# A change to a kernel

A Trainium2 kernel in raw Bass. Each change is traced through the code before it is run; then its result is given, and at the end why.

## The inputs

From the reference program:

~~~python
D_MODEL = 1024
BATCH = 1
SEQ = 256
DEPTH = 2
N_MEM = 256
DN_HEADS = 4
DN_DK = 128
DN_DV = 128
DN_CONV = 4
DN_CHUNK = 64
SWA_HEADS = 8
SWA_KV_HEADS = 2
SWA_DH = 64
WINDOW = 128
XA_HEADS = 4
XA_DH = 128
D_FF = 2816
N_BRANCH = 3
BRANCH_W = 512
DEEPNORM_ALPHA = (2 * DEPTH) ** 0.25
DEEPNORM_BETA = (8 * DEPTH) ** -0.25
LN_EPS = 1e-5
RMS_EPS = 1e-6
NEG_INF = -1e30
IN_SPLITS = (DN_HEADS * DN_DK, DN_HEADS * DN_DK, DN_HEADS * DN_DV, DN_HEADS, DN_HEADS,
             DN_HEADS * DN_DV, SWA_HEADS * SWA_DH, SWA_KV_HEADS * SWA_DH, SWA_KV_HEADS * SWA_DH,
             XA_HEADS * XA_DH, N_BRANCH * D_MODEL)
D_IN = sum(IN_SPLITS)
VALUE_SEGMENTS = (2, 8)
GROUP_WIDTH = D_MODEL // 4
N_GROUPS = 5
MIX_WIDTH = N_GROUPS * GROUP_WIDTH
POOL_WINDOWS = (2, 4, 8, 16)
POOL_CH = GROUP_WIDTH // len(POOL_WINDOWS)
CONV_WIDTH = 31
SHORT_CONV_WIDTH = 3
DIFF_HEADS = 4
DIFF_HEAD_DIM = GROUP_WIDTH // (2 * DIFF_HEADS)
MEM_HEADS = 4
Q_BLOCK = 128
PEER_HEADS = 8
def setup_inputs(seed=0):
    out = dict(first_inputs(seed))
    for name, value in second_inputs(seed + 1).items():
        if name != "x":
            out[name + "_2"] = value
    return out
def setup_inputs(seed=0):
    import zlib
    import numpy as np
    out = dict(_drawn_inputs(seed))
    spreads = {}
    factors = {'mem': 4.434,
     'mem_ln_g': 8.0,
     'mem_ln_b': 8.0,
     'dn_a_log': 2.8,
     'dn_norm_w': 8.0,
     'swa_sinks': 8.0,
     'w_mem_kv': 3.291,
     'conv_ln_g_2': 5.393,
     'conv_ln_b_2': 5.619,
     'diff_qk_norm_2': 5.92,
     'diff_subln_2': 6.026,
     'mem_norm_2': 4.252,
     'mem_qk_norm_2': 4.002,
     'group_norm_2': 2.775,
     'norm_ffn_2': 7.8}
    for name, (base, spread) in spreads.items():
        noise = np.random.default_rng([zlib.crc32(name.encode()), seed]).standard_normal(out[name].shape)
        drawn = base * np.exp(spread * noise) if base else spread * noise
        out[name] = __import__('jax').numpy.asarray(drawn.astype(out[name].dtype))
    for name, factor in factors.items():
        out[name] = (out[name] * factor).astype(out[name].dtype)
    return out
~~~

## The kernel

This version passes the check below. Parts that the changes do not touch are left out, as marked.

~~~python
import math
from contextlib import ExitStack
import numpy as np
import concourse.bass as bass
from concourse import mybir
F32 = mybir.dt.float32
U32 = mybir.dt.uint32
ALU = mybir.AluOpType
ACT = mybir.ActivationFunctionType
AX = mybir.AxisListType
P = 128
D = 1024
KC = D // P
T = 256
TT = T // P
DEPTH = 2
# ... lines 17 to 19 left out
CHUNK = 64
SW_HEADS = 8
SW_DH = 64
# ... lines 23 to 26 left out
BLOCKS = 16
SLAB = BLOCKS * P
RING = 3
# ... lines 30 to 38 left out
WIN_AT = MEM_AT + MEM_SLABS
# ... lines 40 to 42 left out
SLABS = FFN2_AT + GU_SLABS + DOWN_SLABS
REVS = SLABS // RING
TAIL = SLABS % RING
SKIP = (RING - TAIL) % RING
# ... lines 47 to 62 left out
    def __init__(self, sem, per_layer, before=0):
        self.sem, self.per_layer, self.before = sem, per_layer, before
    def at(self, layer, n):
        return layer * self.per_layer + (self.before + n)
class Steps:
    def __init__(self, eng, sem):
        self.eng, self.sem, self.n = eng, sem, 0
    def restart(self):
        self.eng.sem_clear(self.sem)
        self.n = 0
    def did(self, instruction):
        instruction.then_inc(self.sem, 1)
        self.n += 1
    def join(self):
        self.eng.wait_ge(self.sem, self.n)
# ... lines 78 to 83 left out
def first_block(nc, x, x_in, stream, wba, params, memT, mem_ln, consts):
    used = []
    with ExitStack() as ctx:
        def sb(name, *shape):
            return ctx.enter_context(nc.sbuf_tensor(name, [P, *shape], F32))
# ... lines 89 to 91 left out
        def sig(name, per_layer, before=0):
            return Signal(sem(name), per_layer, before)
        bank = [ctx.enter_context(nc.psum_tensor(f"bank{i}", [P, 512], F32)) for i in range(8)]
# ... lines 95 to 103 left out
        arena = sb("arena", 24 * T)
# ... lines 105 to 112 left out
        eps = sb("eps", 2)
# ... lines 114 to 149 left out
        def c_(name, n=P):
            return cst[:, CONST_AT[name]:CONST_AT[name] + n]
# ... lines 152 to 154 left out
        slab_done = sig("slab_done", SLABS + SKIP, RING)
# ... lines 156 to 189 left out
        tok_done = sig("tok_done", 4)
        tok_ready = sig("tok_ready", 4)
# ... lines 192 to 256 left out
        def _(pe):
# ... lines 258 to 279 left out
            def ffn(l, f, at):
                whole = GU_SLABS // RING
                with pe.Fori(0, whole) as i:
                    pe.wait_ge(x_ready.sem, x_ready.at(l, 2 * f * KC))
                    for jj in range(RING):
                        slot = slab_loaded[jj]
# ... lines 286 to 313 left out
            with pe.Fori(0, DEPTH) as l:
# ... lines 315 to 337 left out
                def project(w):
                    weights = slab(l, WIN_AT + w)
# ... lines 340 to 560 left out
        def _(act):
# ... lines 562 to 587 left out
            with act.Fori(0, DEPTH) as l:
# ... lines 589 to 650 left out
                for i in range(4):
                    act.wait_ge(l2_done.sem, l2_done.at(l, i + 1))
                    fn(sq[:, 2 * i:2 * i + 2, :].rearrange("p c t -> p (c t)"), bank[3 + i][:, :], ACT.Sqrt,
                       bias=eps[:, 1:2]).then_inc(l2_std.sem, 1)
# ... lines 655 to 659 left out
                for kv in range(2):
                    rows = slice(kv * SW_DH, (kv + 1) * SW_DH)
# ... lines 662 to 685 left out
                for h in range(HEADS):
                    act.wait_ge(xa_max.sem, xa_max.at(l, h + 1))
                    for qt in range(TT):
                        n = 2 * h + qt
                        fn(prob[:, n * T:n * T + T], bank[ATT[h]][:, qt * T:qt * T + T], ACT.Exp,
                           bias=sm[:, 1, n:n + 1], scale=P ** -0.5,
                           accum_out=sm[:, 2, n:n + 1]).then_inc(xa_exp.sem, 1)
# ... lines 693 to 710 left out
                for h in range(SW_HEADS):
                    for qt in range(TT):
                        a, b = (0, P) if qt == 0 else (P, 3 * P)
                        n = SW_HEADS * qt + h
                        part = prob[:, h * 3 * P + a:h * 3 * P + b]
                        fn(part, part, ACT.Exp, bias=sm[:, 1, n:n + 1],
                           accum_out=sm[:, 2, n:n + 1]).then_inc(sw_exp.sem, 1)
                fn(sm[:, 5, :], sm[:, 4, :], ACT.Exp).then_inc(sw_exp.sem, 1)
                for i in range(2):
                    act.wait_ge(o_ms.sem, o_ms.at(l, i + 1))
                    fn(Y[:, i].rearrange("p h c -> p (h c)"), bank[3 + i][:, :], ACT.Sqrt,
                       bias=eps[:, 1:2]).then_inc(o_std.sem, 1)
# ... lines 723 to 739 left out
        def _(dve):
            v = nc.vector
            step = Steps(dve, dve_step)
            def norm_center(l, n):
                dve.wait_ge(ln_mean.sem, ln_mean.at(l, n + 1))
                for half in range(2):
                    part = y[:, 4 * half:4 * half + 4, :]
# ... lines 747 to 755 left out
            def residual(l, n, pair, b):
                part = slice(2 * pair, 2 * pair + 2)
# ... lines 758 to 795 left out
            with dve.Fori(0, DEPTH) as l:
# ... lines 797 to 839 left out
                    last = v.tensor_tensor(bdiag[:, tt], heads("ident"), row(0, tt), ALU.mult)
# ... lines 841 to 843 left out
                for t in range(3 * HEADS):
# ... lines 845 to 848 left out
                    src, acc = pad[:, w % 3, t % 2, :], conv[:, t % 2, :]
# ... lines 850 to 921 left out
                    step.did(v.tensor_tensor(Y[:, tt], heads("ident"), lt[:, tt], ALU.subtract))
                    dve.wait_ge(lq_done.sem, lq_done.at(l, tt + 1))
                    v.tensor_tensor(X[:, tt], heads("ident"), bank[3 + tt][:, :].rearrange("p (h c) -> p h c", h=HEADS),
                                    ALU.subtract).then_inc(xy_ready.sem, 1)
# ... lines 926 to 948 left out
                def new_values(n):
# ... lines 950 to 952 left out
                    rows = slice(half * CHUNK, P)
# ... lines 954 to 1037 left out
                for pair in range(OUT_SLABS):
                    dve.wait_ge(slab_done.sem, slab_done.at(l, OUT_AT + pair + 1))
# ... lines 1040 to 1047 left out
GT = GROUP // P
N_GROUPS = 5
EPS2 = 1e-6
POOL_EDGE = 8
# ... lines 1052 to 1056 left out
PEER_HEADS, KEYS, TOPK = 8, 128, 16
EXPERTS = KEYS * KEYS
S_MEMK, S_MEMV, S_DQ, S_DK, S_UM, S_DV, S_GATE, S_CONV, S_POOL, S_H, S_BG, S_CG = range(12)
MIX_USES = 12
S_OUT = 12
OUT2_BLOCKS = N_GROUPS * GT * KC
S_KEYS = S_OUT + OUT2_BLOCKS // BLOCKS
S_WQ = S_KEYS + 1
# ... lines 1065 to 1072 stand in the diff
POOL_RCOUNT = ALIBI + DF_HEADS * TT * T
IND32 = POOL_RCOUNT + GT * T
# ... lines 1075 to 1086 left out
M_GROUP = _cols(N_GROUPS * GT)
M_LAM, M_1LAM, M_BASE = (_cols(1) for _ in range(3))
# ... lines 1089 to 1095 stand in the diff
        def sem(name):
            return ctx.enter_context(nc.semaphore("b_" + name))
        def sig(name, per_layer, before=0):
            return Signal(sem(name), per_layer, before)
        bank = [ctx.enter_context(nc.psum_tensor(f"pbank{i}", [P, 512], F32)) for i in range(8)]
# ... lines 1101 to 1104 left out
        xn = sb("xn", KC, T)
        memh = sb("memh", KC, T)
        qall = sb("qall", PEER_HEADS, 2, T)
        flat_q = qall[:, :, :, :].rearrange("p h j t -> p (h j t)")
        memg = flat_q[:, 0:8 * T].rearrange("p (c t) -> p c t", t=T)
        qk = flat_q[:, 8 * T:16 * T].rearrange("p (n t) -> p n t", t=GT * T)
        sq = sb("sq2", KC, T)
# ... lines 1112 to 1147 stand in the diff
        masked = sb("masked", TOPK * TOPK)
        top = sb("top", 2, TOPK)
        topi = sb("topi", 2, TOPK, dt=U32)
        cand = sb("cand", TOPK, TOPK)
        best = sb("best", TT, TOPK)
        besti = sb("besti", TOPK, dt=U32)
# ... lines 1154 to 1167 stand in the diff
        prm_loaded = sig("prm_loaded", 16)
        slab_loaded = [sig(f"slab_loaded{k}", 16 * len(range(k, SLABS2, RING2))) for k in range(RING2)]
        slab_done = sig("slab_done", SLABS2 + SKIP2, RING2)
# ... lines 1171 to 1173 left out
        xn_ready = sig("xn_ready", 2 * KC, KC)
# ... lines 1175 to 1217 left out
        cat_ready = sig("cat_ready", N_GROUPS * GT)
        out_done = sig("out_done", 3)
        x_mixed = sig("x_mixed", 4)
# ... lines 1221 to 1239 stand in the diff
        stored = sem("stored")
        zeroed = sem("zeroed")
# ... lines 1242 to 1247 left out
        def _(sp):
            sp.sem_inc(slab_done.sem, RING2)
            sp.dma_start(cst[:, :], consts).then_inc(in_loaded, 16)
            sp.dma_start(memh[:, :, :], mem2T).then_inc(in_loaded, 16)
            whole = SLABS2 // RING2
            with sp.Fori(0, DEPTH) as l:
                with sp.Fori(0, whole) as rev:
                    for k in range(RING2):
                        sp.wait_ge(slab_done.sem, l * slab_done.per_layer + rev * RING2 + (k + 1))
                        sp.dma_start(ring[:, k].rearrange("p b n -> p (b n)"),
                                     stream[l * SLABS2 + rev * RING2 + k]).then_inc(slab_loaded[k].sem, 16)
                for k in range(SLABS2 % RING2):
# ... lines 1260 to 1268 stand in the diff
            tr = nc.tensor.transpose
            def slab(l, s):
# ... lines 1271 to 1284 left out
            def by_token(out_, w, lhs):
                for tt in range(TT):
                    for k in range(KC):
                        last = mm(out_[:, tt * GROUP:tt * GROUP + GROUP], lhs[:, k, tt * P:tt * P + P],
# ... lines 1289 to 1295 stand in the diff
                def project(u):
                    w = slab(l, u)
# ... lines 1298 to 1301 left out
                    last.then_inc(slab_done.sem, 1)
# ... lines 1303 to 1306 left out
                pe.wait_ge(xn_ready.sem, xn_ready.at(l, KC))
# ... lines 1308 to 1400 left out
                for pair in range(KC // 2):
                    if pair == BANKS:
                        pe.wait_ge(x_mixed.sem, x_mixed.at(l, 1))
                    for half in range(2):
                        for k in range(N_GROUPS * GT):
# ... lines 1406 to 1412 left out
                            if n % BLOCKS == 0:
                                last.then_inc(slab_done.sem, 1)
                    if pair < KC // 2 - 1:
# ... lines 1416 to 1471 stand in the diff
            step = Steps(act, act_step)
            def squares(l, n, src, ready=None):
# ... lines 1474 to 1478 left out
            def root(l, n):
                act.wait_ge(rms_done.sem, rms_done.at(l, n + 1))
                fn(std[:, :], stat[:, 0:T], ACT.Sqrt, bias=eps[:, 0:1]).then_inc(rms_std.sem, 1)
# ... lines 1482 to 1485 left out
            with act.Fori(0, DEPTH) as l:
                step.restart()
                act.wait_ge(x_done.sem, x_done.at(l, 0))
                act.dma_start(prm[:, :], params[l]).then_inc(prm_loaded.sem, 16)
# ... lines 1490 to 1492 left out
                act.wait_ge(xn_ready.sem, xn_ready.at(l, 0))
# ... lines 1494 to 1497 left out
                def projected(u):
                    act.wait_ge(slab_done.sem, slab_done.at(l, u + 1))
# ... lines 1500 to 1518 left out
                for i in range(4):
                    act.wait_ge(qk_ms.sem, qk_ms.at(l, i + 1))
                    fn(sq[:, 2 * i:2 * i + 2, :].rearrange("p c t -> p (c t)"), bank[3 + i][:, :], ACT.Sqrt,
                       bias=eps[:, 0:1]).then_inc(qk_std.sem, 1)
# ... lines 1523 to 1530 left out
                for n in range(16):
                    fn(ds[:, n, :], ds[:, n, :], ACT.Exp, bias=sm[:, 1, n:n + 1],
                       accum_out=sm[:, 2, n:n + 1]).then_inc(ds_exp.sem, 1)
# ... lines 1534 to 1544 left out
                for h in range(DF_HEADS):
                    act.wait_ge(dt_done.sem, dt_done.at(l, h + 1))
                    fn(dT[:, 4 * h:4 * h + 4, :].rearrange("p b q -> p (b q)"), bank[3 + h][:, :],
                       ACT.Copy).then_inc(dt_copied.sem, 1)
                act.wait_ge(do_done.sem, do_done.at(l, 1))
                fn(sq[:, 0:2, :].rearrange("p c t -> p (c t)"), bank[1][:, :], ACT.Square).then_inc(do_sq.sem, 1)
                fn(cat[:, 4:6, :].rearrange("p c t -> p (c t)"), bank[1][:, :], ACT.Copy).then_inc(do_copied.sem, 1)
                for h in range(MA_HEADS):
                    act.wait_ge(mt_done.sem, mt_done.at(l, h + 1))
                    fn(mT[:, 4 * h:4 * h + 4, :].rearrange("p b q -> p (b q)"), bank[3 + h][:, :],
                       ACT.Copy).then_inc(mt_copied.sem, 1)
                act.wait_ge(ccentered.sem, ccentered.at(l, 1))
                fn(csq[:, :, :], cv[:, :, :], ACT.Square).then_inc(csq_ready.sem, 1)
                act.wait_ge(cvar_done.sem, cvar_done.at(l, 1))
                fn(std[:, :], stat[:, T:2 * T], ACT.Sqrt, bias=eps[:, 0:1]).then_inc(cstd.sem, 1)
                act.wait_ge(do_ms.sem, do_ms.at(l, 1))
                fn(sq[:, 2:4, :].rearrange("p c t -> p (c t)"), bank[3][:, :], ACT.Sqrt,
                   bias=eps[:, 0:1]).then_inc(do_std.sem, 1)
                act.wait_ge(mo_done.sem, mo_done.at(l, 1))
                fn(cat[:, 8:10, :].rearrange("p c t -> p (c t)"), bank[2][:, :], ACT.Copy).then_inc(cat_act.sem, 1)
                for i in range(GT):
                    act.wait_ge(cscaled.sem, cscaled.at(l, i + 1))
                    fn(cv[:, i, :], cv[:, i, :], ACT.Silu, bias=prm[:, M_CB + i:M_CB + i + 1]).then_inc(csilu.sem, 1)
                act.wait_ge(pw_done.sem, pw_done.at(l, 1))
                fn(cat[:, 2:4, :].rearrange("p c t -> p (c t)"), bank[0][:, :], ACT.Copy).then_inc(cat_act.sem, 1)
                act.wait_ge(cat_act.sem, cat_act.at(l, 3))
                act.wait_ge(cat_dve.sem, cat_dve.at(l, 2))
                fn(arena[:, 0:N_GROUPS * GT * T], cat[:, :, :].rearrange("p c t -> p (c t)"), ACT.Square).then_inc(cat_sq.sem, 1)
                for k in range(3):
                    act.wait_ge(cat_ms.sem, cat_ms.at(l, k + 1))
                    n = min(2, N_GROUPS - 2 * k) * T
                    at = (N_GROUPS * GT + 2 * k) * T
                    fn(arena[:, at:at + n], bank[4 + k][:, 0:n], ACT.Sqrt, bias=eps[:, 0:1]).then_inc(cat_std.sem, 1)
                squares(l, 1, x, x_mixed)
                root(l, 1)
# ... lines 1580 to 1624 stand in the diff
            step = Steps(dve, dve_step)
            stt = v.scalar_tensor_tensor
# ... lines 1627 to 1630 left out
            def normed(l, n, gains):
                over_root(l, n)
                for c in range(KC):
# ... lines 1634 to 1640 stand in the diff
                v.memset(zero[:], 0.0)
            v.memset(eps[:, 1:2], 0.0)
            v.memset(eps[:, 0:1], EPS2).then_inc(zeroed, 1)
            over_root(0, -1)
            for c in range(KC):
                v.tensor_tensor(memh[:, c, :], memh[:, c, :], rstd[:, :], ALU.mult).then_inc(xn_ready.sem, 1)
            with dve.Fori(0, DEPTH) as l:
# ... lines 1648 to 1670 left out
                dve.wait_ge(slab_done.sem, slab_done.at(l, S_CONV + 1))
# ... lines 1672 to 1766 left out
                for pair in range(KC // 2):
                    if pair < KC // 2 - 1:
                        dve.wait_ge(out_done.sem, out_done.at(l, pair + 1))
                    else:
                        dve.wait_ge(slab_done.sem, slab_done.at(l, S_KEYS))
                    v.tensor_tensor(x[:, 2 * pair:2 * pair + 2, :], x[:, 2 * pair:2 * pair + 2, :],
                                    bank[pair % BANKS][:, :].rearrange("p (c t) -> p c t", c=2),
                                    ALU.add).then_inc(x_mixed.sem, 1)
                normed(l, 1, M_FFN)
                def top16(src, width, mask, val, pos):
# ... lines 1777 to 1786 left out
                        step.did(v.max(val[i][:, 8:16], mask[i]))
                    step.join()
# ... lines 1789 to 1795 stand in the diff
                        dve.sem_inc(sc_read.sem, 1)
                    halves = [scores[:, 0:KEYS], scores[:, KEYS:2 * KEYS]]
                    top16(halves, KEYS, [masked[:, 0:KEYS], masked[:, KEYS:2 * KEYS]], [top[:, 0, :], top[:, 1, :]],
                          [topi[:, 0, :], topi[:, 1, :]])
                    step.did(v.tensor_tensor(cand[:, :, :], top[:, 0, :].unsqueeze(2).broadcast_to([P, TOPK, TOPK]),
# ... lines 1801 to 1807 stand in the diff
                    step.join()
                    iota = cst[:, IOTA16:IOTA16 + TOPK].unsqueeze(1).unsqueeze(1).broadcast_to([P, 2, TOPK, TOPK])
                    step.did(v.tensor_tensor(hot[:, :, :, :], digit[:, :, :].unsqueeze(3).broadcast_to([P, 2, TOPK, TOPK]), iota,
                                             ALU.is_equal))
                    step.join()
                    step.did(v.tensor_tensor(hot[:, :, :, :], hot[:, :, :, :],
                                             topi[:, :, :].unsqueeze(2).broadcast_to([P, 2, TOPK, TOPK]), ALU.mult))
                    step.join()
                    step.did(v.tensor_reduce(pick[:, :, :], hot[:, :, :, :], AX.X, ALU.add))
# ... lines 1817 to 1880 stand in the diff
                W = POOL_EDGE + T + POOL_EDGE
                src = stream_free[S_POOL % BANKS]
                pool.wait_ge(src.sem, src.at(l, S_POOL // BANKS + 1))
                s2, s4, s8 = psum2[:, 0], psum2[:, 1], psum2[:, 2]
# ... lines 1885 to 1893 left out
                for parts, i, s in ((slice(0, half), 0, s2), (slice(half, P), 0, s4), (slice(0, half), 1, s8), (slice(half, P), 1, s2)):
                    at = POOL_RCOUNT + i * T
                    step.did(g.tensor_tensor(pooled[parts, i, :], s[parts, i, POOL_EDGE:POOL_EDGE + T], cst[parts, at:at + T], ALU.mult))
                step.join()
                g.tensor_tensor(pooled[:, :, :], pooled[:, :, :], pp[:, :, POOL_EDGE:POOL_EDGE + T], ALU.subtract).then_inc(pool_ready.sem, 1)
# ... lines 1899 to 1939 stand in the diff
def by_partition(v):
    return np.asarray(v).reshape(-1, P).T
def sw_order(offset=0):
    return np.concatenate([offset + h * SW_DH + np.arange(SW_DH) for i in range(4) for h in (i, i + 4)])
# ... lines 1944 to 1949 left out
        for at, name in ((FFN1_AT, "ffn1"), (FFN2_AT, "ffn2")):
# ... lines 1951 to 1974 left out
        out.append(np.concatenate(cols, axis=1))
# ... lines 1976 to 1987 left out
    return np.concatenate([np.asarray(m[n], np.float32) for n in CONSTS] + [(s < CHUNK).astype(np.float32),
                                                                          (s >= CHUNK).astype(np.float32)], axis=1)
# ... lines 1990 to 2006 left out
        at = {S_POOL: 0, S_CONV: 256, S_GATE: 512, S_DQ: 768, S_DK: 1024, S_H: 1536, S_BG: 1792, S_CG: 2048, S_UM: 2304}
# ... lines 2008 to 2022 left out
        for at, name in ((M_NORM, "norm_mix_2"), (M_MEM, "mem_norm_2"), (M_FFN, "norm_ffn_2"), (M_PSCALE, "pool_scale_2"),
                         (M_CG, "conv_ln_g_2"), (M_CB, "conv_ln_b_2"), (M_GROUP, "group_norm_2")):
            cols = by_partition(a[name][l])
            o[:, at:at + cols.shape[1]] = cols
        for at, name, taps in ((M_DW, "conv_dw_2", TAPS), (M_SW, "sconv_w_2", S_TAPS)):
            o[:, at:at + GT * taps] = np.asarray(a[name][l]).reshape(taps, GT, P).transpose(2, 1, 0).reshape(P, GT * taps)
        for at, g in ((M_DQ, a["diff_qk_norm_2"][l][0]), (M_DK, a["diff_qk_norm_2"][l][1]), (M_SUB, a["diff_subln_2"][l]),
                      (M_MQ, a["mem_qk_norm_2"][l][0]), (M_MK, a["mem_qk_norm_2"][l][1])):
# ... lines 2031 to 2041 left out
def shape_constants_2():
# ... lines 2043 to 2049 left out
        half = [np.minimum(t + w // 2, T) - np.maximum(t - w // 2, 0) for w in (2 << (2 * i), 4 << (2 * i))]
        cols.append(1.0 / np.repeat(np.stack(half), P // 2, axis=0))
    cols += [s // 32 == np.arange(4)[None, :], s // 64 == np.arange(2)[None, :], np.broadcast_to(np.arange(TOPK), (P, TOPK))]
    return np.concatenate([np.asarray(m, np.float32) for m in cols], axis=1)
def second_arrays(a):
    return {
# ... lines 2056 to 2067 stand in the diff
    from concourse.bass_utils import run_bass_kernel_spmd as _run
    arrays = {n: np.ascontiguousarray(m) for n, m in {**first_arrays(a), **second_arrays(a)}.items()}
# ... lines 2070 to 2075 left out
~~~

## The check

Each version is built for the chip and then run in the instruction-level simulator with its race detector on. The run must end, and the outputs must be finite and agree with the reference within bounds. A version can fail by a data race, a semaphore race, a deadlock, NaN or inf, wrong values, a read of memory that it has not written, or a refusal by the build. The simulator fills memory that was never written with NaN and refuses most reads of bytes that still belong to an earlier tile. The race detector takes semaphore waits and drains, with what follows from them, as order. Queue order serves between TensorE's matmuls and transposes, except in the row-tile case below; on another engine it does not order a compute instruction's write after an earlier compute instruction's read, whatever the distance. It also counts as data races, when nothing orders them, two engines on one PSUM bank and 32-partition quadrant, reads included; two matmuls from different row tiles of one tiling mode into one bank and quadrant; and two Pool instructions in which different Q7 cores both read or both write the same 16 partitions, the cores being counted from each operand's start partition. A wait on an engine's compute instruction covers its earlier compute instructions. Most reads of SBUF or PSUM bytes last written under another tensor's name are refused, padding included.

## Change 1, to the kernel above

~~~diff
--- before.py
+++ after.py
@@ -1065,8 +1065,11 @@
 SLABS2 = S_WQ + PEER_HEADS
 RING2 = 4
 SKIP2 = (RING2 - SLABS2 % RING2) % RING2
-ROWS = 4
 PER_HEAD = TT * TOPK
+GATHERS = PEER_HEADS * PER_HEAD
+SLOTS = 8
+DIAGS = 4
+WQ_AT = {2 + 5 * j: 2 + j for j in range(PEER_HEADS - 2)}
 C2 = ["ident", "mean_d", "mean_group", "mean32", "mean64"]
 C2_AT = {name: P * i for i, name in enumerate(C2)}
 ALIBI = P * len(C2)
@@ -1089,7 +1092,7 @@
 M_LP = _cols(4 * DF_DH)
 M_POOLW, M_PW = _cols(GT * P), _cols(GT * GT * P)
 M_COLS = _AT
-def second_block(nc, x, stream, params, mem2T, consts, peer_u, peer_v, out):
+def second_block(nc, x, stream, params, mem2T, consts, peer_uv, out):
     with ExitStack() as ctx:
         def sb(name, *shape, dt=F32):
             return ctx.enter_context(nc.sbuf_tensor(name, [P, *shape], dt))
@@ -1112,36 +1115,31 @@
         std = sb("std2", T)
         rstd = sb("rstd2", T)
         eps = sb("eps2", 2)
-        arena = sb("arena2", 48 * T)
+        edged = GT * (POOL_EDGE + T + POOL_EDGE)
+        arena = sb("arena2", 68 * T + 3 * edged)
         ds = arena[:, 0:16 * T].rearrange("p (n k) -> p n k", k=T)
         pm = arena[:, 16 * T:24 * T].rearrange("p (n k) -> p n k", k=T)
         dT = arena[:, 24 * T:32 * T].rearrange("p (b q) -> p b q", q=P)
         mT = arena[:, 32 * T:40 * T].rearrange("p (b q) -> p b q", q=P)
         kz = arena[:, 40 * T:48 * T].rearrange("p (n k) -> p n k", k=T)
-        u_rows = arena[:, 0:16 * T].rearrange("p (s d) -> p s d", d=D)
-        v_rows = arena[:, 16 * T:32 * T].rearrange("p (s d) -> p s d", d=D)
-        tok = arena[:, 32 * T:40 * T].rearrange("p (t d) -> p t d", d=D)
+        cat = arena[:, 48 * T:58 * T].rearrange("p (c t) -> p c t", t=T)
+        sh, sbg, csq, cv = (arena[:, n * T:(n + GT) * T].rearrange("p (a t) -> p a t", t=T) for n in (58, 60, 62, 64))
+        sg = arena[:, 66 * T:68 * T]
+        psum2 = arena[:, 68 * T:68 * T + 3 * edged].rearrange("p (n a t) -> p n a t", n=3, a=GT)
+        rows = arena[:, 0:64 * T].rearrange("p (s d) -> p s d", d=2 * D)
+        tok = arena[:, 64 * T:72 * T].rearrange("p (t d) -> p t d", d=D)
         acc = tok
+        diag = sb("diag", DIAGS, P)
         mkz = sb("mkz", 4, T)
         dvz = sb("dvz", TT, DF_HEADS, P)
         mvz = sb("mvz", TT, MA_HEADS, P)
         pp = sb("pp", GT, POOL_EDGE + T + POOL_EDGE)
-        psum2 = sb("psum2", 3, GT, POOL_EDGE + T + POOL_EDGE)
         pooled = sb("pooled", GT, T)
-        sg = sb("sg", GT * T)
         cpad = sb("cpad", GT, TAPS - 1 + T)
-        cv = sb("cv", GT, T)
-        csq = sb("csq", GT, T)
         spad = sb("spad", GT, S_TAPS - 1 + T)
-        sh = sb("sh", GT, T)
-        sbg = sb("sbg", GT, T)
-        scv = sg[:, :].rearrange("p (a t) -> p a t", a=GT)
-        cat = sb("cat", N_GROUPS * GT, T)
-        diag = [arena[:, 40 * T:48 * T].rearrange("p (k n) -> p k n", n=P),
-                cat[:, 0:8, :].rearrange("p c t -> p (c t)").rearrange("p (k n) -> p k n", n=P)]
+        scv = sg.rearrange("p (a t) -> p a t", a=GT)
         sm = sb("sm2", 8, 16)
         lam = sb("lam", 8)
-        qcur = sb("qcur", 2, T)
         subk = sq[:, :, :].rearrange("p c t -> p (c t)")
         junk = sb("junk", 2 * DF_DH)
         scores = sb("scores", 2 * KEYS)
@@ -1154,14 +1152,11 @@
         digit = sb("digit", 2, TOPK, dt=U32)
         hot = sb("hot", 2, TOPK, TOPK)
         pick = sb("pick", 2, TOPK)
-        idx_next = sb("idx_next", TT, TOPK, dt=U32)
-        idx_u = sb("idx_u", 2, TT, TOPK, dt=U32)
-        idx_v = sb("idx_v", 2, TT, TOPK, dt=U32)
-        soft = sb("soft", TT, TOPK)
-        gate = sb("gate", TT, TOPK)
-        gsum = sb("gsum", TT, 3)
+        idx = sb("idx", 2, TT, TOPK, dt=U32)
+        soft = sb("soft", 2, TT, TOPK)
+        gate = sb("gate", 2, TT, TOPK)
+        gsum = sb("gsum", 2, TT, 3)
         dots = sb("dots", TT, TOPK)
-        wgt = sb("wgt", TT, TOPK)
         def c_(name):
             return cst[:, C2_AT[name]:C2_AT[name] + P]
         in_loaded = sem("in_loaded")
@@ -1221,19 +1216,16 @@
         tok_done = sig("tok_done", 4)
         tok_ready = sig("tok_ready", 4)
         wq_copied = sig("wq_copied", PEER_HEADS)
-        qcur_ready = sig("qcur_ready", PEER_HEADS)
-        sc_done = sig("sc_done", PEER_HEADS, 1)
+        sc_done = sig("sc_done", PEER_HEADS)
         sc_read = sig("sc_read", PEER_HEADS, 1)
         best_ready = sig("best_ready", TT * PEER_HEADS)
         gate_exp = sig("gate_exp", TT * PEER_HEADS)
         idx_ready = sig("idx_ready", TT * PEER_HEADS)
-        idx_taken = sig("idx_taken", PEER_HEADS, 1)
-        u_loaded = [sig(f"u_loaded{k}", 16 * PEER_HEADS * PER_HEAD // ROWS) for k in range(ROWS)]
-        v_loaded = [sig(f"v_loaded{k}", 16 * PEER_HEADS * PER_HEAD // ROWS) for k in range(ROWS)]
-        u_used = sig("u_used", PEER_HEADS * PER_HEAD, ROWS)
-        v_used = sig("v_used", PEER_HEADS * PER_HEAD, PER_HEAD)
-        diag_ready = sig("diag_ready", TT * PEER_HEADS)
-        gelu_ready = sig("gelu_ready", TT * PEER_HEADS)
+        row_loaded = [sig(f"row_loaded{k}", 16 * GATHERS // SLOTS) for k in range(SLOTS)]
+        u_used = sig("u_used", GATHERS)
+        gelu_ready = sig("gelu_ready", GATHERS // 2)
+        diag_ready = sig("diag_ready", GATHERS)
+        v_used = sig("v_used", GATHERS, SLOTS)
         acc_ready = sig("acc_ready", 4)
         accT_done = sig("accT_done", 4)
         x_done = sig("x_done", 4, 1)
@@ -1260,9 +1252,10 @@
                     sp.wait_ge(slab_done.sem, l * slab_done.per_layer + (whole * RING2 + k + 1))
                     sp.dma_start(ring[:, k].rearrange("p b n -> p (b n)"),
                                  stream[l * SLABS2 + (whole * RING2 + k)]).then_inc(slab_loaded[k].sem, 16)
-            sp.wait_ge(x_done.sem, x_done.at(DEPTH - 1, 4))
-            sp.dma_start(out, x[:, :, :]).then_inc(stored, 16)
-            sp.wait_ge(stored, 16)
+            for tt in range(TT):
+                sp.wait_ge(x_done.sem, x_done.at(DEPTH - 1, 2 * tt + 2))
+                sp.dma_start(out[:, :, tt * P:tt * P + P], x[:, :, tt * P:tt * P + P]).then_inc(stored, 16)
+            sp.wait_ge(stored, 16 * TT)
         @block.tensor
         def _(pe):
             mm = nc.tensor.matmul
@@ -1289,7 +1282,6 @@
                                   w[:, 2 * k:2 * k + 2, :].rearrange("p b n -> p (b n)"),
                                   start=(k == 0), stop=(k == KC - 1))
                 return last
-            pe.sem_inc(sc_done.sem, 1)
             pe.wait_ge(in_loaded, 32)
             mean_squares(0, -1)
             with pe.Fori(0, DEPTH) as l:
@@ -1416,56 +1408,53 @@
                         last.then_inc(out_done.sem, 1)
                 mean_squares(l, 1)
                 def score(h):
-                    pe.wait_ge(tok_ready.sem, tok_ready.at(l, 4))
-                    pe.wait_ge(qcur_ready.sem, l * qcur_ready.per_layer + h + 1)
-                    pe.wait_ge(sc_read.sem, l * sc_read.per_layer + h + sc_read.before)
+                    pe.wait_ge(wq_copied.sem, wq_copied.at(l, h + 1))
+                    pe.wait_ge(sc_read.sem, sc_read.at(l, h))
                     for tt in range(TT):
                         for j in range(2):
-                            last = mm(bank[3][:, (2 * tt + j) * P:(2 * tt + j) * P + P], qcur[:, j, tt * P:tt * P + P],
-                                      subk[:, bass.ds(h * (2 * KEYS) + j * KEYS, KEYS)], start=True, stop=True)
+                            last = mm(bank[3][:, (2 * tt + j) * P:(2 * tt + j) * P + P], qall[:, h, j, tt * P:tt * P + P],
+                                      subk[:, (2 * h + j) * KEYS:(2 * h + j + 1) * KEYS], start=True, stop=True)
                     last.then_inc(sc_done.sem, 1)
-                pe.wait_ge(xn_ready.sem, xn_ready.at(l, 2 * KC))
-                pe.wait_ge(x_mixed.sem, x_mixed.at(l, 4))
-                pe.wait_ge(slab_done.sem, slab_done.at(l, S_KEYS + 1))
-                for h in range(PEER_HEADS):
+                def query(h):
                     w = slab(l, S_WQ + h)
                     if h >= BANKS:
                         pe.wait_ge(wq_copied.sem, wq_copied.at(l, h - BANKS + 1))
                     two_tiles(bank[h % BANKS], w, xn).then_inc(slab_done.sem, 1 + SKIP2 * (h == PEER_HEADS - 1))
-                    if h == 0:
-                        for n in range(4):
-                            for b in range(4):
-                                tt, c = n // 2, 4 * (n % 2) + b
-                                last = tr(bank[3 + n][:, b * P:b * P + P], xn[:, c, tt * P:tt * P + P], c_("ident"))
-                            last.then_inc(tok_done.sem, 1)
-                    elif h in (1, 4):
-                        score(h // 4)
-                def add_rows(h, ends=False):
-                    for n in range(PER_HEAD):
-                        tt, k = n // TOPK, n % TOPK
-                        if k == 0:
-                            pe.wait_ge(diag_ready.sem, l * diag_ready.per_layer + h * TT + (tt + 1))
-                        s = v_loaded[n % ROWS]
-                        pe.wait_ge(s.sem, l * s.per_layer + h * (16 * PER_HEAD // ROWS) + (16 * (n // ROWS) + 16))
-                        for half in range(2):
-                            last = mm(bank[4 + 2 * tt + half][:, :], diag[tt][:, k, :], v_rows[:, n % ROWS, 512 * half:512 * half + 512],
-                                      start=False, stop=ends and k == TOPK - 1)
-                        last.then_inc(v_used.sem, 1)
+                def to_channels(tt):
+                    for j in range(2):
+                        pe.wait_ge(acc_ready.sem, acc_ready.at(l, 2 * tt + 2))
+                        for b in range(4):
+                            c = 4 * j + b
+                            last = tr(bank[2 * tt + j][:, b * P:b * P + P], acc[:, tt, c * P:c * P + P], c_("ident"))
+                        last.then_inc(accT_done.sem, 1)
+                pe.wait_ge(xn_ready.sem, xn_ready.at(l, 2 * KC))
+                pe.wait_ge(x_mixed.sem, x_mixed.at(l, 4))
+                query(0)
                 for n in range(4):
-                    mm(bank[4 + n][:, :], c_("ident"), eps[:, 1:2].broadcast_to([P, 512]), start=True, stop=False)
-                with pe.Fori(0, PEER_HEADS - 2) as h:
-                    score(h + 2)
-                    add_rows(h)
-                add_rows(PEER_HEADS - 2)
-                add_rows(PEER_HEADS - 1, True)
-                pe.wait_ge(acc_ready.sem, acc_ready.at(l, 4))
-                for n in range(4):
-                    if n == 3:
-                        pe.wait_ge(x_done.sem, x_done.at(l, 1))
                     for b in range(4):
-                        c, tt = 2 * n + b // 2, b % 2
-                        last = tr(bank[4 + n % 3][:, b * P:b * P + P], acc[:, tt, c * P:c * P + P], c_("ident"))
-                    last.then_inc(accT_done.sem, 1)
+                        tt, c = n // 2, 4 * (n % 2) + b
+                        last = tr(bank[4 + n][:, b * P:b * P + P], xn[:, c, tt * P:tt * P + P], c_("ident"))
+                    last.then_inc(tok_done.sem, 1)
+                pe.wait_ge(slab_done.sem, slab_done.at(l, S_KEYS + 1))
+                score(0)
+                query(1)
+                for n in range(GATHERS):
+                    h, tt, k = n // PER_HEAD, n // TOPK % TT, n % TOPK
+                    if n % PER_HEAD == 0 and h < PEER_HEADS - 1:
+                        score(h + 1)
+                    if n in WQ_AT:
+                        query(WQ_AT[n])
+                    if n == 0:
+                        pe.wait_ge(tok_ready.sem, tok_ready.at(l, 4))
+                    if n == GATHERS - TOPK // 2:
+                        to_channels(0)
+                    pe.wait_ge(diag_ready.sem, diag_ready.at(l, n + 1))
+                    for half in range(2):
+                        last = mm(bank[4 + 2 * tt + half][:, :], diag[:, n % DIAGS, :],
+                                  rows[:, n % SLOTS, D + 512 * half:D + 512 * half + 512],
+                                  start=(h == 0 and k == 0), stop=(h == PEER_HEADS - 1 and k == TOPK - 1))
+                    last.then_inc(v_used.sem, 1)
+                to_channels(1)
         @block.scalar
         def _(act):
             fn = nc.scalar.activation
@@ -1580,45 +1569,39 @@
                 loaded = slab_loaded[S_KEYS % RING2]
                 act.wait_ge(loaded.sem, loaded.at(l, 16 * (S_KEYS // RING2 + 1)))
                 fn(subk[:, :], ring[:, S_KEYS % RING2].rearrange("p b n -> p (b n)"), ACT.Copy).then_inc(slab_done.sem, 1)
-                def queries(h, copied=PEER_HEADS):
-                    act.wait_ge(wq_copied.sem, wq_copied.at(l, copied))
-                    act.wait_ge(sc_done.sem, l * sc_done.per_layer + h + sc_done.before)
-                    fn(qcur[:, :, :].rearrange("p j t -> p (j t)"),
-                       qall[:, :, :, :].rearrange("p h j t -> p (h j t)")[:, bass.ds(h * (2 * T), 2 * T)],
-                       ACT.Copy).then_inc(qcur_ready.sem, 1)
-                def softmax_exp(h, tt):
-                    act.wait_ge(best_ready.sem, l * best_ready.per_layer + h * TT + (tt + 1))
-                    fn(gate[:, tt, :], best[:, tt, :], ACT.Exp, bias=gsum[:, tt, 0:1],
-                       accum_out=gsum[:, tt, 1:2]).then_inc(gate_exp.sem, 1)
-                def gelu(h, tt):
-                    act.wait_ge(u_used.sem, l * u_used.per_layer + h * PER_HEAD + (u_used.before + TOPK * (tt + 1)))
-                    fn(dots[:, tt, :], dots[:, tt, :], ACT.Gelu).then_inc(gelu_ready.sem, 1)
-                for h in range(PEER_HEADS):
+                def query(h):
                     act.wait_ge(slab_done.sem, slab_done.at(l, S_WQ + h + 1))
                     fn(qall[:, h].rearrange("p j t -> p (j t)"), bank[h % BANKS][:, :], ACT.Copy).then_inc(wq_copied.sem, 1)
-                    if h == 0:
-                        queries(0, 1)
-                        for n in range(4):
-                            act.wait_ge(tok_done.sem, tok_done.at(l, n + 1))
-                            fn(tok[:, n // 2, 512 * (n % 2):512 * (n % 2) + 512], bank[3 + n][:, :],
-                               ACT.Copy).then_inc(tok_ready.sem, 1)
-                    elif h == 2:
-                        queries(1, 2)
-                    elif h in (4, 5):
-                        softmax_exp(0, h - 4)
+                def softmax_exp(h, tt):
+                    act.wait_ge(best_ready.sem, best_ready.at(l, h * TT + tt + 1))
+                    fn(gate[:, h % 2, tt, :], best[:, tt, :], ACT.Exp, bias=gsum[:, h % 2, tt, 0:1],
+                       accum_out=gsum[:, h % 2, tt, 1:2]).then_inc(gate_exp.sem, 1)
+                def to_tokens(tt, half):
+                    act.wait_ge(v_used.sem, v_used.at(l, GATHERS - TOPK * (1 - tt)))
+                    fn(acc[:, tt, 512 * half:512 * half + 512], bank[4 + 2 * tt + half][:, :],
+                       ACT.Copy).then_inc(acc_ready.sem, 1)
+                query(0)
+                for n in range(4):
+                    act.wait_ge(tok_done.sem, tok_done.at(l, n + 1))
+                    fn(tok[:, n // 2, 512 * (n % 2):512 * (n % 2) + 512], bank[4 + n][:, :],
+                       ACT.Copy).then_inc(tok_ready.sem, 1)
+                query(1)
                 for tt in range(TT):
-                    softmax_exp(1, tt)
-                    gelu(0, tt)
-                with act.Fori(0, PEER_HEADS - 2) as h:
-                    queries(h + 2)
-                    for tt in range(TT):
-                        softmax_exp(h + 2, tt)
-                        gelu(h + 1, tt)
-                for tt in range(TT):
-                    gelu(PEER_HEADS - 1, tt)
-                act.wait_ge(v_used.sem, v_used.at(l, v_used.per_layer))
-                for n in range(4):
-                    fn(acc[:, n // 2, 512 * (n % 2):512 * (n % 2) + 512], bank[4 + n][:, :], ACT.Copy).then_inc(acc_ready.sem, 1)
+                    softmax_exp(0, tt)
+                for pair in range(GATHERS // 2):
+                    n = 2 * pair
+                    h, tt, k = n // PER_HEAD, n // TOPK % TT, n % TOPK
+                    act.wait_ge(u_used.sem, u_used.at(l, n + 2))
+                    fn(dots[:, tt, k:k + 2], dots[:, tt, k:k + 2], ACT.Gelu).then_inc(gelu_ready.sem, 1)
+                    for at in (n, n + 1):
+                        if at - 3 in WQ_AT:
+                            query(WQ_AT[at - 3])
+                    if k == TOPK // 2 - 2 and h < PEER_HEADS - 1:
+                        softmax_exp(h + 1, tt)
+                    if n == GATHERS - 3 * TOPK // 4:
+                        to_tokens(0, 0)
+                        to_tokens(0, 1)
+                to_tokens(1, 0)
         @block.vector
         def _(dve):
             v = nc.vector
@@ -1634,7 +1617,6 @@
                     stt(xn[:, c, :], x[:, c, :], prm[:, gains + c:gains + c + 1], rstd[:, :], ALU.mult,
                         ALU.mult).then_inc(xn_ready.sem, 1)
             dve.sem_inc(sc_read.sem, 1)
-            dve.sem_inc(u_used.sem, u_used.before)
             dve.sem_inc(v_used.sem, v_used.before)
             dve.sem_inc(x_done.sem, 1)
             for zero in (cpad, spad, pp, dvz, mvz):
@@ -1789,7 +1771,7 @@
                     for i in range(n):
                         step.did(v.max_index(pos[i][:, 8:16], val[i][:, 8:16], mask[i]))
                 def topk(h, tt):
-                    dve.wait_ge(sc_done.sem, l * sc_done.per_layer + h + (sc_done.before + 1))
+                    dve.wait_ge(sc_done.sem, sc_done.at(l, h + 1))
                     step.did(v.tensor_copy(scores[:, :], bank[3][:, 2 * KEYS * tt:2 * KEYS * (tt + 1)]))
                     step.join()
                     if tt == 1:
@@ -1801,7 +1783,7 @@
                                              top[:, 1, :].unsqueeze(1).broadcast_to([P, TOPK, TOPK]), ALU.add))
                     step.join()
                     top16([cand[:, :, :].rearrange("p a b -> p (a b)")], TOPK * TOPK, [masked[:, :]], [best[:, tt, :]], [besti[:, :]])
-                    v.tensor_scalar(gsum[:, tt, 0:1], best[:, tt, 0:1], -1.0, None, ALU.mult).then_inc(best_ready.sem, 1)
+                    v.tensor_scalar(gsum[:, h % 2, tt, 0:1], best[:, tt, 0:1], -1.0, None, ALU.mult).then_inc(best_ready.sem, 1)
                     step.join()
                     step.did(v.tensor_scalar(digit[:, 0, :], besti[:, :], 4, None, ALU.logical_shift_right))
                     step.did(v.tensor_scalar(digit[:, 1, :], besti[:, :], TOPK - 1, None, ALU.bitwise_and))
@@ -1817,64 +1799,61 @@
                     step.join()
                     step.did(v.tensor_scalar(pick[:, 1, :], pick[:, 1, :], prm[:, M_BASE:M_BASE + 1], None, ALU.add))
                     step.join()
-                    dve.wait_ge(idx_taken.sem, l * idx_taken.per_layer + h + idx_taken.before)
-                    stt(idx_next[:, tt, :], pick[:, 0, :], float(KEYS), pick[:, 1, :], ALU.mult, ALU.add).then_inc(idx_ready.sem, 1)
-                def products(h, tt, part=range(TOPK)):
-                    for k in part:
-                        n = tt * TOPK + k
-                        s = u_loaded[n % ROWS]
-                        dve.wait_ge(s.sem, l * s.per_layer + h * (16 * PER_HEAD // ROWS) + (16 * (n // ROWS) + 16))
-                        u = u_rows[:, n % ROWS, :]
-                        v.tensor_tensor_reduce(u, u, tok[:, tt, :], 1.0, 0.0, ALU.mult, ALU.add,
-                                               dots[:, tt, k:k + 1]).then_inc(u_used.sem, 1)
+                    stt(idx[:, h % 2, tt, :], pick[:, 0, :], float(KEYS), pick[:, 1, :], ALU.mult, ALU.add).then_inc(idx_ready.sem, 1)
                 def softmax(h, tt):
-                    dve.wait_ge(gate_exp.sem, l * gate_exp.per_layer + h * TT + (tt + 1))
-                    step.did(v.reciprocal(gsum[:, tt, 2:3], gsum[:, tt, 1:2]))
+                    dve.wait_ge(gate_exp.sem, gate_exp.at(l, h * TT + tt + 1))
+                    total, r = gsum[:, h % 2, tt, 1:2], gsum[:, h % 2, tt, 2:3]
+                    step.did(v.reciprocal(r, total))
                     step.join()
-                    step.did(v.tensor_scalar(soft[:, tt, :], gate[:, tt, :], gsum[:, tt, 2:3], None, ALU.mult))
+                    step.did(v.tensor_scalar(soft[:, h % 2, tt, :], gate[:, h % 2, tt, :], r, None, ALU.mult))
                     step.join()
-                def weights(h, tt):
-                    dve.wait_ge(gelu_ready.sem, l * gelu_ready.per_layer + h * TT + (tt + 1))
-                    step.did(v.tensor_tensor(wgt[:, tt, :], soft[:, tt, :], dots[:, tt, :], ALU.mult))
-                    step.join()
-                    dve.wait_ge(v_used.sem, l * v_used.per_layer + h * PER_HEAD + TOPK * (tt + 1))
-                    v.tensor_tensor(diag[tt], c_("ident").unsqueeze(1).broadcast_to([P, TOPK, P]),
-                                    wgt[:, tt, :].unsqueeze(2).broadcast_to([P, TOPK, P]), ALU.mult).then_inc(diag_ready.sem, 1)
-                def head(h):
-                    first, second = range(TOPK // 2), range(TOPK // 2, TOPK)
-                    for tt in range(TT):
-                        products(h, tt, first)
-                        if tt == 1:
-                            weights(h, 0)
-                        softmax(h, tt)
-                        topk(h + 1, tt)
-                        products(h, tt, second)
-                    weights(h, 1)
-                dve.wait_ge(tok_ready.sem, tok_ready.at(l, 4))
+                def product(n):
+                    tt, k, slot = n // TOPK % TT, n % TOPK, n % SLOTS
+                    loaded = row_loaded[slot]
+                    dve.wait_ge(loaded.sem, loaded.at(l, 16 * (n // SLOTS + 1)))
+                    u = rows[:, slot, 0:D]
+                    v.tensor_tensor_reduce(u, u, tok[:, tt, :], 1.0, 0.0, ALU.mult, ALU.add,
+                                           dots[:, tt, k:k + 1]).then_inc(u_used.sem, 1)
+                def weigh(n):
+                    h, tt, k = n // PER_HEAD, n // TOPK % TT, n % TOPK
+                    dve.wait_ge(gelu_ready.sem, gelu_ready.at(l, n // 2 + 1))
+                    dve.wait_ge(v_used.sem, v_used.at(l, n - DIAGS + 1))
+                    v.tensor_scalar(diag[:, n % DIAGS, :], c_("ident"), dots[:, tt, k:k + 1], soft[:, h % 2, tt, k:k + 1],
+                                    ALU.mult, ALU.mult).then_inc(diag_ready.sem, 1)
+                def add_channels(tt):
+                    for j in range(2):
+                        dve.wait_ge(accT_done.sem, accT_done.at(l, 2 * tt + j + 1))
+                        part = x[:, 4 * j:4 * j + 4, tt * P:tt * P + P]
+                        v.tensor_tensor(part, part, bank[2 * tt + j][:, :].rearrange("p (c t) -> p c t", c=4),
+                                        ALU.add).then_inc(x_done.sem, 1)
                 topk(0, 0)
                 topk(0, 1)
-                head(0)
-                step.join()
-                with dve.Fori(0, PEER_HEADS - 2) as h:
-                    step.restart()
-                    head(h + 1)
-                    step.join()
-                step.restart()
+                dve.wait_ge(tok_ready.sem, tok_ready.at(l, 4))
                 for tt in range(TT):
-                    softmax(PEER_HEADS - 1, tt)
-                    products(PEER_HEADS - 1, tt)
-                for tt in range(TT):
-                    weights(PEER_HEADS - 1, tt)
-                for n in range(4):
-                    dve.wait_ge(accT_done.sem, accT_done.at(l, n + 1))
-                    v.tensor_tensor(x[:, 2 * n:2 * n + 2, :], x[:, 2 * n:2 * n + 2, :],
-                                    bank[4 + n % 3][:, :].rearrange("p (c t) -> p c t", c=2), ALU.add).then_inc(x_done.sem, 1)
+                    softmax(0, tt)
+                for n in range(GATHERS):
+                    h, tt, k = n // PER_HEAD, n // TOPK % TT, n % TOPK
+                    product(n)
+                    if n % 2 == 1 and n > 2:
+                        weigh(n - 3)
+                        weigh(n - 2)
+                    if h < PEER_HEADS - 1:
+                        if k == TOPK // 2 - 1:
+                            topk(h + 1, tt)
+                        if k == 3 * TOPK // 4 - 1:
+                            softmax(h + 1, tt)
+                    if n == GATHERS - TOPK // 4:
+                        add_channels(0)
+                weigh(GATHERS - 2)
+                weigh(GATHERS - 1)
+                dve.wait_ge(v_used.sem, v_used.at(l, GATHERS))
+                v.tensor_copy(acc[:, 1, 512:1024], bank[7][:, :]).then_inc(acc_ready.sem, 1)
+                add_channels(1)
                 step.join()
         @block.gpsimd
         def _(pool):
             g = nc.gpsimd
             step = Steps(pool, pool_step)
-            pool.sem_inc(idx_taken.sem, 1)
             pool.wait_ge(zeroed, 1)
             with pool.Fori(0, DEPTH) as l:
                 step.restart()
@@ -1899,41 +1878,14 @@
                 def passed(signal, value):
                     pool.wait_ge(signal.sem, value)
                     pool.sem_inc(pool_passed, 1)
-                def numbers(h, turn):
-                    passed(idx_ready, l * idx_ready.per_layer + h * TT + TT)
-                    g.tensor_copy(idx_u[:, turn], idx_next[:, :, :]).then_inc(idx_taken.sem, 1)
-                    passed(idx_taken, l * idx_taken.per_layer + h + (idx_taken.before + 1))
-                def gather(table, idx, place, n, loaded):
-                    g.indirect_dma_start(out=place[:, n % ROWS, :], out_offset=None, in_=table,
-                                         in_offset=bass.IndirectOffsetOnAxis(ap=idx[:, n // TOPK, n % TOPK:n % TOPK + 1], axis=0)
-                                         ).then_inc(loaded[n % ROWS].sem, 16)
-                def gather_u(h, turn, n):
-                    passed(u_used, l * u_used.per_layer + h * PER_HEAD + (u_used.before - ROWS + n + 1))
-                    gather(peer_u, idx_u[:, turn], u_rows, n, u_loaded)
-                def gather_v(h, turn, n):
-                    passed(v_used, l * v_used.per_layer + h * PER_HEAD + (v_used.before - ROWS + n + 1))
-                    gather(peer_v, idx_v[:, turn], v_rows, n, v_loaded)
-                def keep(turn):
-                    step.did(g.tensor_copy(idx_v[:, turn], idx_u[:, turn]))
-                    step.join()
-                def gathers(h, turn):
-                    keep(turn)
-                    numbers(h + 1, 1 - turn)
-                    for n in range(PER_HEAD):
-                        gather_u(h + 1, 1 - turn, n)
-                        gather_v(h, turn, n)
-                numbers(0, 0)
-                for n in range(PER_HEAD):
-                    gather_u(0, 0, n)
-                with pool.Fori(0, PEER_HEADS // 2 - 1) as pair:
-                    step.restart()
-                    for turn in range(2):
-                        gathers(pair * 2 + turn, turn)
-                step.restart()
-                gathers(PEER_HEADS - 2, 0)
-                keep(1)
-                for n in range(PER_HEAD):
-                    gather_v(PEER_HEADS - 1, 1, n)
+                for n in range(GATHERS):
+                    h, tt, k = n // PER_HEAD, n // TOPK % TT, n % TOPK
+                    if k == 0:
+                        passed(idx_ready, idx_ready.at(l, h * TT + tt + 1))
+                    passed(v_used, v_used.at(l, n - SLOTS + 1))
+                    g.indirect_dma_start(out=rows[:, n % SLOTS, :], out_offset=None, in_=peer_uv,
+                                         in_offset=bass.IndirectOffsetOnAxis(ap=idx[:, h % 2, tt, k:k + 1], axis=0)
+                                         ).then_inc(row_loaded[n % SLOTS].sem, 16)
 def tiles_of(w):
     k, n = w.shape
     return w.reshape(k // P, P, n // P, P).transpose(2, 1, 0, 3)
@@ -2056,12 +2008,12 @@
         "stream_2": slab_stream_2(a), "params_2": layer_params_2(a),
         "memT_2": np.ascontiguousarray(np.asarray(a["mem_2"])[0].reshape(T, KC, P).transpose(2, 1, 0)),
         "consts_2": shape_constants_2(),
-        "table_u": np.asarray(a["peer_u_2"]).reshape(DEPTH * EXPERTS, D), "table_v": np.asarray(a["peer_v_2"]).reshape(DEPTH * EXPERTS, D),
+        "table_uv": np.concatenate([np.asarray(a["peer_u_2"]), np.asarray(a["peer_v_2"])], axis=2).reshape(DEPTH * EXPERTS, 2 * D),
     }
 def build_program(nc, ap):
     with nc.sbuf_tensor("x_keep", [P, KC, T], F32) as x:
         first_block(nc, x, ap["x_in"], ap["stream"], ap["wba"], ap["params"], ap["memT"], ap["mem_ln"], ap["consts"])
-        second_block(nc, x, ap["stream_2"], ap["params_2"], ap["memT_2"], ap["consts_2"], ap["table_u"], ap["table_v"], ap["out"])
+        second_block(nc, x, ap["stream_2"], ap["params_2"], ap["memT_2"], ap["consts_2"], ap["table_uv"], ap["out"])
 def kernel(**a):
     import concourse.bacc as _bacc
     from concourse import mybir as _mybir
~~~

### Trace

1. Hunks in order.
- Constants: `ROWS` goes; `GATHERS`=256, `SLOTS`=8, `DIAGS`=4, `WQ_AT` come.
- Signature: one table `peer_uv`.
- SBUF: `arena` becomes 68T+3*edged; `cat`, `sh`, `sbg`, `csq`, `cv`, `sg`, `psum2` move into it; `rows` and `tok` overlay it; `diag` is its own tensor; `qcur` goes; `idx`, `soft`, `gate`, `gsum` gain a parity dim.
- Semaphores: `sc_done` loses its offset; `row_loaded`, `u_used`, `gelu_ready`, `diag_ready`, `v_used` are recounted; `qcur_ready`, `idx_taken` go.
- SP: the output leaves in two token halves.
- PE: the tail is unrolled; `query(0)` precedes the key-slab wait; banks 0-3 take the return transposes.
- ACT, DVE, Pool: tails unrolled to match.
- Host: one concatenated table.

2. Extents. T=256, `edged`=2*272=544, so `arena` has 17408+1632=19040 floats. `rows` covers 0..16383 (8 slots of 2048). `tok` covers 16384..18431, inside the arena, over `cv`, `sg` and the head of `psum2`. Every view belongs to tensor `arena2`, so no bytes change tensor name.

3. May the first gather overwrite `cat` or `ds` while they are in use? Gather 0 needs `idx_ready`, from DVE `topk(0,0)`, which waits `sc_done`, from PE `score(0)`, after the output projection on PE. ACT's reads of those views precede its `wq_copied` increment, on which `score(0)` waits. `tok` is written by ACT after `tok_done`, itself after `xn_ready` 2*KC. Closed by those waits.

4. Row ring. With `before`=8, gather n waits `v_used` for n-7 uses. Gathers 0..7 pass on the initial 8; gather 8 needs matmul 0 done; gather 255 needs 248 uses. Use n follows `diag_ready` n+1, which follows the GELU and product n, so the in-place product on the U half is covered too. DVE waits 16*(n//8+1) on the slot's semaphore, and at most one DMA per slot is in flight.

5. `dots` is rewritten by product n, 32 after its last read in `weigh(n-32)`. Queue order alone would not serve on DVE. Row n was gathered after `v_used` reached n-7, which follows diagonal n-8, so `row_loaded` carries the order. `idx[h%2]` is rewritten two heads later, after products of the old head waited for its gathers. `best[:, tt]` is rewritten after `softmax` waited `gate_exp`.

6. Could the pipeline stall? First trip: DVE product 3, then `weigh(0)` and `weigh(1)`, need GELU pair 0, which needs `u_used` 2: supplied. PE at n=2 issues `query(2)`; ACT copies it at `at`=5, when PE needs only diagonals 0 and 1. Middle: `score(2)` at n=32 needs `topk(1,...)`'s predecessor read, `sc_read` 2 after the seed, and the third query copy; both are earlier. Last: ACT `to_tokens(0)` follows pair 244 and needs 240 uses; PE `to_channels(0)` stands before n=248; DVE `add_channels(0)` follows product 252, when diagonals to 249 exist. No cycle appears.

7. Banks. Query banks 0..2 (`BANKS` acts as 3 by the bank usage), scores in bank 3, accumulation in 4..7. Token transposes now use 4..7; the accumulation starts after `tok_ready` 4. Final transposes in 0..3 come after all query copies and the last `topk` read. `acc_ready` has ACT and DVE as writers, but PE waits for 2 (DVE's increment needs `v_used` 256, past that wait) and then for all 4.

8. `slab_done` has two incrementing engines in this stretch. S_KEYS = 12 + 80/16 = 17, S_WQ = 18, SLABS2 = 26. ACT counts slab 17 with `fn(subk[:, :], ring[:, S_KEYS % RING2]...).then_inc(slab_done.sem, 1)`; PE counts slab 18 with `query(0)`. The removed order was `pe.wait_ge(slab_done.sem, slab_done.at(l, S_KEYS + 1))` before the query loop, so ACT's increment preceded PE's. Now the order is `query(0)`, the four transposes, then that wait.

9. Is ACT's copy ordered before `query(0)` by anything else printed? PE waits `xn_ready.at(l, 2 * KC)`, from DVE `normed`, which needs ACT's `root(l, 1)`. That root stands before the `subk` copy on ACT, so it orders nothing after it. `x_mixed` 4 is earlier still. `slab(l, 18)` concerns slab 18's load, whose slot 2 was freed by slab 14. So the two increments are unordered.

10. Consequence in layer 0, values including the seed of 4. After slab 16 the count is 21. PE's wait is for 4+18=22: either ACT's copy or PE's own `query(0)` meets it. For PE's data this is harmless, since `score(0)` waits `wq_copied` 1, and ACT's `query(0)` follows the `subk` copy.

11. SP is different. Refilling slab 21 (slot 21%4=1, the slot of slab 17) is rev=5, k=1: `sp.wait_ge(slab_done.sem, ... 20 + 2)` = 22. If `query(0)` finishes first, 22 is reached while ACT may still read slot 1, and the DMA overwrites the keys. ACT's own wait for slab 18 needs 23, so it holds, but SP's does not. No line of SP waits for ACT's copy otherwise. The wait can be met by different increments.

12. Timing: the ACT copy moves 2048 elements, about 1.9 µs by the Trainium skill's ScalarE page on its rate, while DVE runs eight `stt` and PE sixteen matmuls. The copy probably lands first in a run, so values would likely be right; that is no ordering.

13. Remaining places. `diag` via `tensor_scalar` takes two fp32 [P,1] scalars, of one dtype. Accumulation uses `start` only at h=0, k=0 on each bank, so no other group clears its bits. The output halves wait x_done 2 and 4 plus offset. The step clears still follow joins. The table's row width 2D matches `rows`. These hold.

14. Weighing: the data pipeline closes through `v_used` and `row_loaded`. The open fault is step 11: ACT's and PE's increments of `slab_done` are unordered, and the SP and PE waits for 22 can be met by either. Ambiguity of the wait is there on every schedule; the overwrite of slot 1 is only possible. A semaphore race is forecast.

Verdict before the run: it fails with a semaphore race (chance of passing: 13 in 100).

### Result

The version failed with a semaphore race.

~~~text
SemaphoreRace: PE (I-4349) increments semaphore 193:b_slab_done from 22 to 23 and is not ordered after SP (I-11930)'s wait for it >= 22, which can be met by Activation (I-6070) (incremented it to 22) and also by this update: on hardware the wait may pass after either.
~~~

## Trying a fix

Steps 8 to 11 found this fault: PE's 22 to 23 is `query(0)`, Activation's 21 to 22 the `subk` copy, and SP's wait for 22 refills slab 21. A repair must put PE's increment after Activation's; the `S_KEYS + 1` wait does so before `query(0)`.

~~~diff
--- before.py
+++ after.py
@@ -1430,4 +1430,5 @@
                 pe.wait_ge(xn_ready.sem, xn_ready.at(l, 2 * KC))
                 pe.wait_ge(x_mixed.sem, x_mixed.at(l, 4))
+                pe.wait_ge(slab_done.sem, slab_done.at(l, S_KEYS + 1))
                 query(0)
                 for n in range(4):
@@ -1436,5 +1437,4 @@
                         last = tr(bank[4 + n][:, b * P:b * P + P], xn[:, c, tt * P:tt * P + P], c_("ident"))
                     last.then_inc(tok_done.sem, 1)
-                pe.wait_ge(slab_done.sem, slab_done.at(l, S_KEYS + 1))
                 score(0)
                 query(1)
~~~

Before `query(0)` only Activation can supply 22, so PE's 23 now follows the increment that SP's wait counted. Activation's copy needs its slab and `root(l, 1)`, not a query, so no cycle arises. Counts and space are unchanged. Another mixed signal, `acc_ready`, is separated by `v_used`. The remaining risk is a second fault hidden in the unrolled tail or at the layer boundary, where some waits are not printed. Chance of passing: 85 in 100.

The patched version passed the check.

The pass confirms that the moved wait removes the reported race, and that the simulator finds no other fault in the tail; the patched version was not run on a chip. It cures the fault. It gives up the start of `query(0)` and of the token transposes ahead of the key copy, which need only their own inputs. The "must" in the text before the run is too strong, since the two increments need an order only while they share `slab_done`. A separate semaphore for that copy, in place of its `slab_done` increment, with the later counts adjusted, and awaited by PE before `score(0)` and by SP before refilling the slot, could likely keep the overlap; this is untested.

## Why change 1 failed

The deciding rule is the race detector's: an increment that a wait for at least a count did not count, but that could help meet it in place of one that it counted, is safe only when it is ordered after that wait, or after the increments that the wait counted. Before the change, PE's wait for the key copy stood ahead of the whole query loop and gave the second order.

A chip could be harmed, if PE counted first, by a refill of the slot while ACT still read the keys.

The trace in hindsight. Steps 8, 9 and 11 decided it and hold: the two counting engines, the missing order between them, and the refill that either could release.

Step 6 is false at "`topk(1,...)`'s predecessor read": the second `sc_read` increment after the seed comes from `topk(1, 1)` itself, issued after product 23, before PE needs it for `score(2)` at n = 32. The conclusion stands.

Step 8's "four transposes" are four groups of four, which does not change the argument.

Step 7 took `BANKS` as 3 from usage, and step 12's sixteen matmuls rest on the left-out `two_tiles`. The pass of the patched version settles, for the simulator, the doubts over the row ring, banks and stalls.

To carry over. When a wait is moved past an instruction that increments a semaphore shared by several engines, check for every waiter, the DMA refill included, that a later slab's count cannot stand in for the earlier slab's.
